# A change to a kernel

A Trainium2 kernel in raw Bass. Each change is traced through the code before it is run; then its result is given, and at the end why.

## The inputs

From the reference program:

~~~python
D_MODEL = 1024
BATCH = 1
SEQ = 512
DEPTH = 2
CHUNK = 64
MEM_LEN = 256
Q_BLOCK = 128
RMS_EPS = 1e-6
NEG_INF = -1e30
FOX_HEAD_DIM = 64
FOX_HEADS = (D_MODEL // 2) // FOX_HEAD_DIM
DIFF_QK_DIM = 64
DIFF_V_DIM = 2 * DIFF_QK_DIM
DIFF_HEADS = (D_MODEL // 2) // DIFF_V_DIM
ATTN_IN_WIDTH = 3 * FOX_HEADS * FOX_HEAD_DIM + FOX_HEADS + DIFF_HEADS * (4 * DIFF_QK_DIM + DIFF_V_DIM)
MLSTM_HEADS = 4
MLSTM_V_DIM = D_MODEL // MLSTM_HEADS
MLSTM_QK_DIM = MLSTM_V_DIM // 2
MLSTM_CONV = 4
MLSTM_IN_WIDTH = 2 * MLSTM_HEADS * MLSTM_QK_DIM + 2 * MLSTM_HEADS * MLSTM_V_DIM + 2 * MLSTM_HEADS
XATTN_HEADS = 4
XATTN_HEAD_DIM = D_MODEL // XATTN_HEADS
D_FF = 256 * math.ceil(8 * D_MODEL / 3 / 256)
FFN_CONV = 3
N_EVEN = (DEPTH + 1) // 2
N_ODD = DEPTH // 2
DEPTH_2 = 1
A_WIDTH = D_MODEL // 2
A_HEAD = 64
A_HEADS = A_WIDTH // A_HEAD
A_DECAY_RANK = 64
A_ICLR_RANK = 64
A_GATE_RANK = 128
GN_EPS = 64e-5
B_WIDTH = D_MODEL // 2
B_BLOCKS = 8
B_BLOCK = B_WIDTH // B_BLOCKS
def setup_inputs(seed=0):
    out = dict(first_inputs(seed))
    for name, value in second_inputs(seed + 1).items():
        if name != "x":
            out[name + "_2"] = value
    return out
def setup_inputs(seed=0):
    import zlib
    import numpy as np
    out = dict(_drawn_inputs(seed))
    spreads = {}
    factors = {'xattn_norm': 8.0,
     'mem_norm': 3.641,
     'diff_lk1': 4.104,
     'diff_lq2': 4.137,
     'mlstm_b_i': 62.53,
     'mlstm_head_norm': 3.059,
     'w2_2': 2.888,
     'a0_2': 3.747,
     'lnx_g_2': 8.0,
     'lnx_b_2': 18.074,
     'b_rgate_2': 26.23,
     'b_igate_2': 6.768,
     'b_rg_2': 8.49,
     'b_re_2': 10.85,
     'g_final_2': 9.606,
     'conv_b_2': 2.695,
     'g_ffn_2': 2.857,
     'b_ada_f_2': 3.122}
    for name, (base, spread) in spreads.items():
        noise = np.random.default_rng([zlib.crc32(name.encode()), seed]).standard_normal(out[name].shape)
        drawn = base * np.exp(spread * noise) if base else spread * noise
        out[name] = __import__('jax').numpy.asarray(drawn.astype(out[name].dtype))
    for name, factor in factors.items():
        out[name] = (out[name] * factor).astype(out[name].dtype)
    return out
~~~

## The kernel

This version passes the check below. Parts that the changes do not touch are left out, as marked.

~~~python
import math
from contextlib import ExitStack
import concourse.bass as bass
import numpy as np
from concourse import mybir
ACT = mybir.ActivationFunctionType
ALU = mybir.AluOpType
AX = mybir.AxisListType
F32 = mybir.dt.float32
F32R = mybir.dt.float32r
I32 = mybir.dt.int32
P = 128
T = 512
D = 1024
# ... lines 15 to 17 left out
HALF = P // 2
# ... lines 19 to 26 left out
FOX_PAIRS = 4
DIFF_HEADS = 4
FOX_HEADS = 8
# ... lines 30 to 33 left out
CHUNK = 64
NCHUNK = T // CHUNK
GROUPS, PER_GROUP, EXPERTS, FE = 4, 8, 32, 256
ROWS_AHEAD = 4
# ... lines 38 to 40 left out
STEPS = MOE_TILES // 2
MAIN_PLACE = tuple(e + e // 2 for e in range(EXPERTS))
MORE_PLACE = tuple(3 * o + 2 for o in range(MORE))
# ... lines 44 to 71 left out
def first_loads(sp, units, skip=0):
# ... lines 73 to 78 left out
    def __init__(self, eng, sem, i=0, per=0):
        self.eng, self.sem, self.base, self.n = eng, sem, i * per, 0
# ... lines 81 to 85 left out
class Core:
    def __init__(self, nc, ctx, A, where):
        self.nc, self.A, self.where = nc, A, where
        self.signals_of = None
        def sb(name, shape, dt=F32):
            return ctx.enter_context(nc.sbuf_tensor(name, shape, dt))
# ... lines 92 to 113 left out
        self.ring = WeightRing(list(slots), list(slots_r), [ctx.enter_context(nc.semaphore(f"weights_ready{s}")) for s in range(SLOTS)])
        self.bank = [ctx.enter_context(nc.psum_tensor(f"bank{b}", [P, 512], F32)) for b in range(8)]
# ... lines 116 to 124 left out
        first = numbers[0]
# ... lines 126 to 131 left out
        sem = lambda name: self.flag(ctx, name)
        sb = lambda name, shape, dt=F32: ctx.enter_context(nc.sbuf_tensor(f"{tag}_{name}", shape, dt))
# ... lines 134 to 148 left out
    nc.tensor.matmul(out, left.hi, right.hi, start=first, stop=False)
    nc.tensor.matmul(out, left.hi, right.lo, start=False, stop=False)
    return nc.tensor.matmul(out, left.lo, right.hi, start=False, stop=last)
def idle_products(g, bank, n):
    for _ in range(n):
        g.nc.tensor.matmul(g.bank[bank][:, 0:P], g.ones[:, :], g.ident[:, :], start=True, stop=True)
# ... lines 155 to 160 left out
        self.g, self.gain, self.shift, self.bank, self.early = g, gain, shift, g.bank[7], early
# ... lines 162 to 364 left out
        self.squared, self.summed, self.rooted, self.inverted, self.wide, self.table = (
            g.flag(ctx, n) for n in ("new_squared", "new_summed", "new_rooted", "new_inverted", "new_wide", "new_table"))
# ... lines 367 to 453 left out
def stage_dense_residual(g, units, coming, src, gate=None, columns=None, gain=None, early=True, prepare=False, moe=None):
# ... lines 455 to 457 left out
    with ExitStack() as ctx:
        sem, sb = g.stage(ctx, f"dense{units.base[0]}")
# ... lines 460 to 475 left out
        def steps(eng, step, between=None):
            def both(i):
# ... lines 478 to 489 left out
        def _(sp):
            def both(i, more=()):
# ... lines 492 to 621 left out
FOX_UNITS = tuple(range(DIFF_HEADS, DIFF_HEADS + FOX_PAIRS))
UNITS = FOX_PAIRS + DIFF_HEADS
# ... lines 624 to 628 left out
VALUES, V_TURNED, HEAD_MEAN = 0, 1, 7
# ... lines 630 to 632 left out
def stage_attention(g, units, coming):
# ... lines 634 to 639 left out
    place = lambda u: u - DIFF_HEADS if u in FOX_UNITS else FOX_PAIRS + u
    STARTS = (0, 32, 64, 96)
    turned_into = lambda u, m: LAST_TURNED if (u, m) == (UNITS - 1, 1) else TURNED
    K = STARTS[-1] + FOX_HEADS
    ROWS = (slice(0, 32 + FOX_HEADS), slice(HALF, K))
    with ExitStack() as ctx:
        sem, sb = g.stage(ctx, "attention")
# ... lines 647 to 673 left out
        later = sb("later", [P, T])
# ... lines 675 to 691 left out
        def _(pe):
# ... lines 693 to 735 left out
            def values(u):
# ... lines 737 to 788 left out
            for t in range(TT):
                mm = nc.tensor.matmul(g.bank[0][0:K, t * P:T], logs[:, t, :], later[:, 0:T - t * P], start=(t == 0), stop=(t == TT - 1),
                                      skip_group_check=True)
            mm.then_inc(sums_done, 1)
            pe.wait_ge(masks_ready, 15)
            for u in range(UNITS):
                more = u + 1 < UNITS
# ... lines 796 to 812 left out
        def _(act):
# ... lines 814 to 859 left out
            low, high, left, right, both = slice(0, HALF), slice(HALF, P), slice(0, HALF), slice(HALF, P), slice(0, P)
# ... lines 861 to 873 left out
            for u in range(UNITS):
                more = u + 1 < UNITS
# ... lines 876 to 914 left out
        def _(dve):
# ... lines 916 to 940 left out
            def split_sums():
                dve.wait_ge(sums_rounded, 1)
                for first in STARTS[1::2]:
                    low = slice(first, first + FOX_HEADS)
# ... lines 945 to 1001 left out
def stage_cross_attention(g, units, coming, layer):
# ... lines 1003 to 1007 left out
    with ExitStack() as ctx:
        sem, sb = g.stage(ctx, f"cross{layer}")
# ... lines 1010 to 1045 left out
        def _(pe):
# ... lines 1047 to 1062 left out
            def values(i, first=False):
# ... lines 1064 to 1276 left out
        sem, sb = g.stage(ctx, f"up{layer}")
# ... lines 1278 to 1364 left out
def stage_mlstm(g, units, coming):
    nc = g.nc
    units.begin()
    H, VD, W = ML_HEADS, 2 * P, 2 * P
    scale = P ** -0.5
    LOW = 32
    K = LOW + H
    with ExitStack() as ctx:
        sem, sb = g.stage(ctx, "mlstm")
# ... lines 1374 to 1401 left out
        later = sb("later", [P, T])
        logs = sb("logs", [P, TT, K])
        gate_z, gate_e, gate_s, gate_s2, gate_p = (sb(f"gate_{n}", [P, TT * H]) for n in ("z", "e", "s", "s2", "p"))
        both, of_head = sb("both", [2 * H, K]), sb("of_head", [K, H])
# ... lines 1406 to 1423 left out
        def _(pe):
# ... lines 1425 to 1443 left out
            def scores(i, kb):
                A, B = (g.bank[6], g.bank[7]) if kb % 2 == 0 else (g.bank[4], g.bank[5])
# ... lines 1446 to 1471 left out
            def first_projections():
# ... lines 1473 to 1493 left out
                for t in range(TT):
                    mm = nc.tensor.matmul(g.bank[6][0:K, t * P:T], logs[:, t, :], later[:, 0:T - t * P], start=False, stop=(t == TT - 1),
                                          skip_group_check=True)
# ... lines 1497 to 1564 left out
        def _(act):
# ... lines 1566 to 1592 left out
            def weights(i, kb):
# ... lines 1594 to 1746 left out
        sem, sb = g.stage(ctx, f"modulation{first}")
        self.g, self.first, self.n, self.ap = g, first, n, g.A["modulation"]
# ... lines 1749 to 1753 left out
        self.c, self.product = pair(g.xn, 0), pair(g.xn, 1)
# ... lines 1755 to 1786 left out
        sb = lambda name, shape: ctx.enter_context(nc.sbuf_tensor(f"rec_{name}", shape, F32))
# ... lines 1788 to 1795 left out
        sb = lambda name, shape: ctx.enter_context(nc.sbuf_tensor(f"rec_{name}", shape, F32))
# ... lines 1797 to 1800 left out
def stage_recurrent_in(g, rec, units, coming):
# ... lines 1802 to 1804 left out
    with ExitStack() as ctx:
        sem, sb = g.stage(ctx, "recurrent_in")
# ... lines 1807 to 1849 left out
        def _(act):
# ... lines 1851 to 1865 left out
            nc.scalar.activation(small[0], small[0], ACT.Exp, scale=-1.0).then_inc(lam_exp, 1)
# ... lines 1867 to 1953 left out
def stage_recurrent_gates(g, rec, rw, units):
# ... lines 1955 to 1960 left out
    with ExitStack() as ctx:
        sem, sb = g.stage(ctx, "recurrent_gates")
        xc_done, xc_read, weights_scaled, low_done, low_ready, up_done, up_read = (
            sem(n) for n in ("xc_done", "xc_read", "weights_scaled", "low_done", "low_ready", "up_done", "up_read"))
# ... lines 1965 to 1968 left out
        low, gate_low = sb("low", [P, T]), sb("gate_low", [P, T])
# ... lines 1970 to 1983 left out
        def _(pe):
            def lows(bank, c0, tiles, last):
                for k in tiles:
                    nc.tensor.matmul(g.bank[bank][:, :], now_w[:, k, c0:c0 + P], g.xn[:, k, :], start=(k == 0), stop=False,
                                     skip_group_check=True)
# ... lines 1989 to 1992 left out
            def up(n):
                _, _, weights, source, _, _ = ups[n]
# ... lines 1995 to 1998 left out
                nc.tensor.matmul(g.bank[RING[n % len(RING)]][:, :], weights, source, start=True, stop=True).then_inc(up_done, 1)
# ... lines 2000 to 2017 left out
            pe.wait_ge(low_ready, 2)
# ... lines 2019 to 2027 left out
            pe.wait_ge(low_ready, 3)
            for n in range(2 * AT, 3 * AT):
                up(n)
        @block.scalar
        def _(act):
# ... lines 2033 to 2036 left out
            for m in range(AT):
                act.wait_ge(xc_read, m + 1)
                nc.scalar.activation(decay[:, m, :], rec.gate_r[:, m, :], ACT.Exp, scale=rec.minus_twice_rate[:, m:m + 1]).then_inc(gates_exp, 1)
# ... lines 2040 to 2044 left out
                nc.scalar.activation(decay[:, m, :], decay[:, m, :], ACT.Sqrt).then_inc(root_done, 1)
            act.wait_ge(low_done, 1)
            for half, f in zip(halves, (ACT.Tanh, ACT.Copy)):
                nc.scalar.activation(low[half, :], g.bank[LOW][half, :], f).then_inc(low_ready, 1)
            for n, (out, m, _, _, f, bias) in enumerate(ups):
# ... lines 2050 to 2055 stand in the diff
        @block.gpsimd
        def _(pool):
            nc.gpsimd.memset(one[:, :], 1.0).then_inc(ones_ready, 1)
            pool.wait_ge(ones_ready, 1)
            nc.gpsimd.memset(one[:, 0:T:CHUNK], 0.0).then_inc(ones_ready, 1)
            for m in range(AT):
                pool.wait_ge(h_ready, m + 1)
                pool.wait_ge(up_read, 2 * m + 2)
                nc.gpsimd.tensor_scalar(rw.y[:, m, :], rec.a[:, m, :], -1.0, g.col("k_a", m), ALU.add, ALU.mult).then_inc(rates_ready, 1)
        @block.vector
        def _(dve):
# ... lines 2067 to 2069 left out
            for j, part in enumerate(halves):
                own.did(nc.vector.tensor_tensor(before_w[:, :, part], now_w[:, :, part], mu(j, HALF), ALU.mult))
# ... lines 2072 to 2118 left out
def stage_rwkv_chunks(g, rec, rw):
    nc = g.nc
    C, PAIRS = CHUNK, AT
    LEVELS = int(math.log2(C))
    UNIT = PAIRS * C
    TWO = range(2)
    ROUNDS = NCHUNK // 2
    both = [slice(h * HALF, (h + 1) * HALF) for h in range(2)]
    with ExitStack() as ctx:
        sem, sb = g.stage(ctx, "chunks")
        S = [sb(f"S{p}", [P, PAIRS, C]) for p in TWO]
# ... lines 2130 to 2134 left out
        def carve(*shape):
            n = int(np.prod(shape))
            i = next(i for i, place in enumerate(places) if place.shape[1] >= n)
            here, places[i] = places[i][:, 0:n], places[i][:, n:]
            if len(shape) == 2:
                return here.rearrange("p (a n) -> p a n", n=C)
            return here.rearrange("p (a b n) -> p a b n", b=shape[1], n=C)
        chunks = []
        for p in TWO:
            w = Chunk()
            w.al = carve(LEVELS, PAIRS, C)
            w.ars = [carve(PAIRS, 2, C) for _ in TWO]
            w.Mb, w.Mk = carve(PAIRS, 2, C), carve(PAIRS, 2, C)
            w.bk = carve(2, PAIRS, C)
            w.dl, w.en, w.epv = (carve(PAIRS, C) for _ in range(3))
            w.eps = [carve(PAIRS, C) for _ in TWO]
            w.bt, w.kt, w.vt = (carve(PAIRS, C) for _ in range(3))
            w.vs = carve(PAIRS, C)
# ... lines 2153 to 2158 stand in the diff
                sem(f"{n}{p}") for n in ("level_ready", "w_done", "w_ready", "z_done", "zt_done", "inverse_step"))
            w.rhs_done, w.rhs_ready, w.u_done, w.u_ready, w.y_done, w.y_ready, w.s_done = (
                sem(f"{n}{p}") for n in ("rhs_done", "rhs_ready", "u_done", "u_ready", "y_done", "y_ready", "s_done"))
            chunks.append(w)
        s_added, s_ready, passed = sem("s_added"), sem("s_ready"), sem("passed")
        block = ctx.enter_context(nc.Block())
        eye = g.cols("eye", C)
        tri = g.cols("tri", 2 * C).rearrange("p (a b) -> p a b", b=C)
        level = lambda l: g.cols("levels", LEVELS * C)[:, l * C:(l + 1) * C]
        spread = lambda m: m.unsqueeze(1).broadcast_to([P, PAIRS, *m.shape[1:]])
        wide = lambda b: g.bank[b][:, 0:UNIT].rearrange("p (a b) -> p a b", b=C)
        now = lambda a, i, p: a[:, :, bass.ds(i * 2 * C + p * C, C)]
        steps = 2 * LEVELS - 1
        rate = -math.exp(-0.5)
        @block.scalar
        def _(act):
            def inverse_decay(i, p, w):
                after(act, w.scaled, 4 * i)
                nc.scalar.activation(w.en, now(rw.L, i, p), ACT.Exp, scale=-rate).then_inc(w.exps_ready, 1)
            def decay(i, p, w):
                after(act, s_ready, 2 * i - 3 + p if i >= 2 else 0)
                nc.scalar.activation(w.eps[i % 2], now(rw.L, i, p), ACT.Exp, scale=rate).then_inc(w.exps_ready, 1)
            def decay_ahead(i, w):
                act.wait_ge(w.diff_ready, i + 1)
                nc.scalar.activation(w.epv, w.dl, ACT.Exp, scale=rate).then_inc(w.exps_ready, 1)
# ... lines 2184 to 2187 left out
            for i in range(ROUNDS):
                for p, w in enumerate(chunks):
                    act.wait_ge(w.pairs_done, 4 * i + 3)
                    nc.scalar.activation(w.bk.rearrange("p a b n -> p (a b n)"), g.bank[(2, 7)[p]][:, :], ACT.Copy).then_inc(w.tokens_read, 1)
                    act.wait_ge(w.pairs_done, 4 * i + 4)
                    nc.scalar.activation(w.vs, wide(3), ACT.Copy).then_inc(w.tokens_read, 1)
                for l in range(1, LEVELS):
                    for w in chunks:
                        act.wait_ge(w.w_done, LEVELS * i + l + 1)
                        nc.scalar.activation(w.Wt, wide(w.w_bank), ACT.Copy).then_inc(w.w_ready, 1)
                    if i + 1 < ROUNDS and l <= 2:
                        inverse_decay(i + 1, l - 1, chunks[l - 1])
                        decay(i + 1, l - 1, chunks[l - 1])
                    if i + 1 < ROUNDS and l == 3:
                        for w in chunks:
                            decay_ahead(i + 1, w)
                for p, w in enumerate(chunks):
                    act.wait_ge(w.rhs_done, i + 1)
                    nc.scalar.activation(w.rhs, wide(7), ACT.Copy).then_inc(w.rhs_ready, 1)
# ... lines 2207 to 2213 stand in the diff
                for p, w in enumerate(chunks):
                    after(pool, w.pairs_done, 4 * i)
                    nc.gpsimd.tensor_copy(w.vt, now(rec.v, i, p)).then_inc(w.v_copied, 1)
            copy_values(0)
            for i in range(ROUNDS):
                for w in chunks:
                    pool.wait_ge(w.pairs_read, 2 * i + 1)
                    nc.gpsimd.tensor_tensor(w.al[:, 0, :, :], w.Mb[:, :, 0, :], spread(level(0)), ALU.mult).then_inc(w.level_ready, 1)
                for l in range(1, LEVELS):
                    for w in chunks:
                        nc.gpsimd.tensor_tensor(w.al[:, l, :, :], w.Mb[:, :, 0, :], spread(level(l)), ALU.mult).then_inc(w.level_ready, 1)
# ... lines 2225 to 2227 left out
        def _(dve):
            def difference(i, p, w):
                after(dve, w.exps_ready, 3 * i)
                nc.vector.tensor_tensor(w.dl, now(rw.L, i, p), now(rec.ell, i, p), ALU.subtract).then_inc(w.diff_ready, 1)
            def scale_keys(i, p, w):
                after(dve, w.pairs_done, 4 * i - 1)
                dve.wait_ge(w.exps_ready, 3 * i + 2)
                nc.vector.tensor_tensor(w.bt, now(rw.b, i, p), w.en, ALU.mult).then_inc(w.scaled, 1)
                nc.vector.tensor_tensor(w.kt, now(rec.k, i, p), w.en, ALU.mult).then_inc(w.scaled, 1)
            def scale_queries(i, p, w):
                after(dve, w.y_done, i - 1)
                nc.vector.tensor_tensor(w.ars[i % 2][:, :, 1, :], now(rec.r, i, p), w.eps[i % 2], ALU.mult).then_inc(w.scaled, 1)
                dve.wait_ge(w.exps_ready, 3 * i + 3)
                nc.vector.tensor_tensor(w.ars[i % 2][:, :, 0, :], now(rw.nkk, i, p), w.epv, ALU.mult).then_inc(w.scaled, 1)
            nc.vector.memset(S[0][:, :, :], 0.0).then_inc(s_added, 1)
            for p, w in enumerate(chunks):
                difference(0, p, w)
            for p, w in enumerate(chunks):
                scale_keys(0, p, w)
                scale_queries(0, p, w)
            for i in range(ROUNDS):
                for w in chunks:
                    for j, m in enumerate((w.Mb, w.Mk)):
# ... lines 2251 to 2261 stand in the diff
                            dve.wait_ge(w.z_done, (LEVELS - 2) * i + l)
                            dve.wait_ge(w.inverse_step, steps * i + 2 * l)
                            nc.vector.tensor_tensor(w.M, wide(w.z_bank), w.M, ALU.add).then_inc(w.inverse_step, 1)
                        dve.wait_ge(w.zt_done, (LEVELS - 1) * i + l)
                        nc.vector.tensor_tensor(w.MT, wide(w.zt_bank), w.MT, ALU.add).then_inc(w.inverse_step, 1)
                    if i + 1 < ROUNDS:
                        if l == 1:
                            for p, w in enumerate(chunks):
                                difference(i + 1, p, w)
                        if l in (2, 3):
                            scale_keys(i + 1, l - 2, chunks[l - 2])
                        if l == 4:
                            for p, w in enumerate(chunks):
                                scale_queries(i + 1, p, w)
                for p, w in enumerate(chunks):
# ... lines 2277 to 2283 stand in the diff
        def _(pe):
            def product(bank, left, right, width=C):
                for n in range(PAIRS):
# ... lines 2287 to 2292 stand in the diff
                    pe.wait_ge(w.scaled, 4 * i + 4)
                    for j, left in enumerate((w.bt, w.kt)):
                        if p == 1:
# ... lines 2296 to 2301 stand in the diff
                                mm = nc.tensor.matmul(g.bank[(2, 7)[p]][h, (j * PAIRS + n) * C:(j * PAIRS + n + 1) * C], src[h, n, :],
                                                      g.ident[h, h], start=True, stop=True)
                    mm.then_inc(w.pairs_done, 1)
# ... lines 2305 to 2311 stand in the diff
                    product(3, lambda h, n: w.vt[h, n, :], lambda h, n: g.ident[h, h]).then_inc(w.pairs_done, 1)
                for p, w in enumerate(chunks):
                    pe.wait_ge(w.level_ready, LEVELS * i + 1)
                    if p == 1:
                        pe.wait_ge(w.pairs_read, 2 * i + 2)
# ... lines 2317 to 2359 stand in the diff
    W = 2 * P
    MEAN, VAR, BONUS, WIDE = (4, 5, 6, 7), 4, (5, 6, 7, 3), (5, 6, 7, 4)
    with ExitStack() as ctx:
        sem, sb = g.stage(ctx, "merge")
# ... lines 2364 to 2372 left out
        rk, sq, std, inv = rw.nkk, rw.b, g.std, g.rstd
        sig, merged = rw.L, rec.rkv[:, 0:KT, :]
# ... lines 2375 to 2394 left out
        def _(pe):
# ... lines 2396 to 2405 left out
            def values(i, first=False):
# ... lines 2407 to 2418 left out
            for m in range(AT):
                nc.tensor.matmul(g.bank[MEAN[m]][:, :], g.head_sum[:, :], rw.y[:, m, :], start=True, stop=True).then_inc(mean_done, 1)
# ... lines 2421 to 2444 left out
        def _(act):
# ... lines 2446 to 2471 left out
            for m in range(AT):
                act.wait_ge(centred, m + 1)
                nc.scalar.activation(sq[:, m, :], rw.y[:, m, :], ACT.Square).then_inc(squared, 1)
# ... lines 2475 to 2514 left out
        def _(dve):
# ... lines 2516 to 2535 left out
            for m in range(AT):
                own.wait()
                v.tensor_tensor(g.mix[:, m, :], rw.y[:, m, :], rec.gate[:, m, :], ALU.mult).then_inc(mix_ready, 1)
# ... lines 2539 to 2551 left out
class Experts:
    UP, DOWN = 4 * 2 * FE, D
    def __init__(self, nc, ctx, g, A, rkv):
        sb = lambda name, shape, dt=F32: ctx.enter_context(nc.sbuf_tensor(f"moe_{name}", shape, dt))
        sem = lambda name: ctx.enter_context(nc.semaphore(f"moe_{name}"))
# ... lines 2557 to 2560 left out
        self.more_up, self.more_down = sb("more_up", [P, 2, MORE], I32), sb("more_down", [P, MORE], I32)
# ... lines 2562 to 2576 left out
        self.w_up, self.w_down = A["experts_up"], A["experts_down"]
    def gather(self, pool, n):
        pool.indirect_dma_start(out=self.gather_rows[n % ROWS_AHEAD], out_offset=None, in_=self.rows,
                                in_offset=bass.IndirectOffsetOnAxis(ap=self.token[:, n:n + 1], axis=0),
                                bounds_check=T - 1, oob_is_err=False).then_inc(self.gathered[n % ROWS_AHEAD], 16)
    def load_up(self, sp, e):
        for s in range(2):
            sp.dma_start(self.main_ups[e % 4][s], self.w_up[(2 * e + s) * P:(2 * e + s + 1) * P, :]).then_inc(self.up_ready[e % 4], 16)
    def load_down(self, sp, e):
        for j in range(2):
            sp.dma_start(self.main_downs[e % 4][j], self.w_down[e * P:(e + 1) * P, j * D:(j + 1) * D]).then_inc(self.down_ready[e % 4], 16)
def stage_router(g, moe):
    nc = g.nc
    LOGITS = GROUPS + EXPERTS
    with ExitStack() as ctx:
        sem, sb = g.stage(ctx, "router")
# ... lines 2593 to 2600 left out
        top, first, total = sb("top", [P, TT]), sb("first", [P, TT]), sb("total", [P, TT])
# ... lines 2602 to 2607 left out
        second = sb("second", [P, TT])
        hot = sb("hot", [P, 2, TT, EXPERTS])
        both = sb("both", [P, TT, EXPERTS])
        earlier = sb("earlier", [P, P])
        more, more_start = sb("more", [P, EXPERTS]), sb("more_start", [P, EXPERTS])
# ... lines 2613 to 2619 left out
        place = sb("place", [P, STEPS])
# ... lines 2621 to 2674 left out
        def _(act):
# ... lines 2676 to 2682 left out
            nc.scalar.activation(exps[:, :, :], exps[:, :, :], ACT.Exp).then_inc(exp_done, 1)
            act.wait_ge(to_exp, 2)
            nc.scalar.activation(second[:, :], second[:, :], ACT.Exp).then_inc(exp_done, 1)
        @block.vector
        def _(dve):
# ... lines 2688 to 2715 left out
            v.tensor_tensor(second[:, :], best[:, 1, :], best[:, 0, :], ALU.subtract).then_inc(to_exp, 1)
# ... lines 2717 to 2719 left out
            v.tensor_tensor(both[:, :, :], hot[:, 0, :, :], hot[:, 1, :, :], ALU.add).then_inc(chosen, 1)
# ... lines 2721 to 2756 left out
            do(v.scalar_tensor_tensor(place[:, :], g.bank[7][:, 0:STEPS], -1.0, empty[:, :], ALU.add, ALU.add))
            do(v.tensor_copy(moe.pair[:, :], place[:, :]))
# ... lines 2759 to 2764 left out
def after(eng, semaphore, count):
    if not isinstance(count, int) or count > 0:
        eng.wait_ge(semaphore, count)
def stage_experts(g, moe, out_ap):
# ... lines 2769 to 2771 left out
    main_at, more_at = ({place: i for i, place in enumerate(places)} for places in (MAIN_PLACE, MORE_PLACE))
    main_step, more_step = [p // 2 for p in MAIN_PLACE], [p // 2 for p in MORE_PLACE]
    with ExitStack() as ctx:
        sem, sb = g.stage(ctx, "experts")
# ... lines 2776 to 2782 stand in the diff
        back_turned, back_read = sem("back_turned"), sem("back_read")
        down_done, out_read_act, out_read_dve = sem("down_done"), sem("out_read_act"), sem("out_read_dve")
# ... lines 2785 to 2791 stand in the diff
        diagonals, tile_turned, added = sem("diagonals"), sem("tile_turned"), sem("added")
        tile_squared, meaned, rooted, inverted, scaled, final_act, final_dve, stored, table = (
            sem(n) for n in ("tile_squared", "meaned", "rooted", "inverted", "scaled", "final_act", "final_dve", "stored", "root_table"))
        pairs = moe.pair_rows.rearrange("(t p c) n -> t p (c n)", p=P, c=2)
# ... lines 2796 to 2799 left out
        inverse = [moe.slots[4 + t][:, 2 * D + P:2 * D + 2 * P] for t in range(TT)]
        x_of = [g.x[:, :, t * P:(t + 1) * P] for t in range(TT)]
        y_of = [g.mix[:, :, t * P:(t + 1) * P] for t in range(TT)]
        silu, act_in, back = sb("silu", [P, FE]), sb("act", [P, FE]), sb("back", [P, 2, P])
# ... lines 2804 to 2814 stand in the diff
                sp.dma_start(pair_rows[t], pairs[t]).then_inc(loaded[t], 16)
            for t in range(TT):
                sp.wait_ge(final_act, t + 1)
                sp.wait_ge(final_dve, t + 1)
                sp.dma_start(out_ap[:, :, t * P:(t + 1) * P], g.mix[:, :, t * P:(t + 1) * P]).then_inc(stored, 16)
            sp.wait_ge(stored, 16 * TT)
        @block.gpsimd
# ... lines 2822 to 2832 stand in the diff
                                             bounds_check=EXPERTS * P - 1, oob_is_err=False).then_inc(more_down_ready[o % 2], 16)
            for n in range(1, ROWS_AHEAD):
                moe.gather(nc.gpsimd, n)
            for here in more_ups:
                nc.gpsimd.memset(here, 0.0).then_inc(cleared, 1)
            pool.wait_ge(cleared, len(more_ups))
# ... lines 2839 to 2845 left out
            for n in range(STEPS):
# ... lines 2847 to 2849 left out
                for o in range(MORE - 1):
                    if more_step[o] == n + 1:
# ... lines 2852 to 2854 left out
                nc.gpsimd.indirect_dma_start(out=moe.pair_rows, out_offset=bass.IndirectOffsetOnAxis(ap=moe.pair[:, n:n + 1], axis=0),
                                             in_=out[n % 2], in_offset=None,
                                             bounds_check=2 * T - 1, oob_is_err=False).then_inc(scattered[n % 2], 16)
                for o in range(MORE - 2):
                    if more_step[o] == n:
                        pool.wait_ge(down_done, 2 * n + 2)
# ... lines 2861 to 2864 left out
        def _(pe):
            def turn(n):
                pe.wait_ge(gathered[n % ROWS_AHEAD], 16 * (n // ROWS_AHEAD) + 16)
                after(pe, turn_read_act, n)
                after(pe, turn_read_dve, n)
# ... lines 2870 to 2874 left out
            def up(n):
                pe.wait_ge(turn_read_act, n + 1)
                pe.wait_ge(turn_read_dve, n + 1)
                weights, more = [], None
                for place in (2 * n, 2 * n + 1):
                    if place in main_at:
                        e = main_at[place]
                        pe.wait_ge(moe.up_ready[e % 4], 32 * (e // 4) + 32)
# ... lines 2883 to 2892 stand in the diff
                    if k == KT // 2 - 1:
                        mm.then_inc(up_half_done, 1)
                mm.then_inc(up_done, 1)
            def turn_back(n):
# ... lines 2897 to 2900 left out
            def down(n):
                pe.wait_ge(back_read, n + 1)
                after(pe, out_read_act, n)
                after(pe, out_read_dve, n)
                weights = []
                for place in (2 * n, 2 * n + 1):
                    if place in main_at:
                        e = main_at[place]
                        pe.wait_ge(moe.down_ready[e % 4], 32 * (e // 4) + 32)
                        weights.append(moe.main_downs[e % 4])
                    else:
                        o = more_at[place]
                        pe.wait_ge(more_down_ready[o % 2], 16 * (o // 2) + 16)
                        weights.append([moe.more_downs[o % 2][:, j * D:(j + 1) * D] for j in range(2)])
                for h in range(2):
# ... lines 2916 to 2919 left out
                    mm.then_inc(down_done, 1)
# ... lines 2921 to 2957 left out
        def _(act):
# ... lines 2959 to 2962 left out
            def read_up(n):
                act.wait_ge(up_done, n + 1)
# ... lines 2965 to 2969 left out
            for n in range(STEPS):
# ... lines 2971 to 2974 left out
                act.wait_ge(down_done, 2 * n + 1)
# ... lines 2976 to 3001 left out
        def _(dve):
# ... lines 3003 to 3006 left out
            def product(n):
                dve.wait_ge(silu_done, n + 1)
                after(dve, back_turned, n)
                nc.vector.tensor_tensor(act_in[:, :], silu[:, :], g.bank[2 + n % 2][:, FE:2 * FE], ALU.mult).then_inc(product_done, 1)
# ... lines 3011 to 3029 left out
            for n in range(STEPS):
# ... lines 3031 to 3037 left out
                dve.wait_ge(down_done, 2 * n + 2)
# ... lines 3039 to 3084 left out
def lay_out(v):
# ... lines 3086 to 3101 left out
    for l in range(2):
# ... lines 3103 to 3105 left out
        up = v["ffn_w_up"][l]
# ... lines 3107 to 3126 left out
def lay_out_second(v, a, table):
# ... lines 3128 to 3145 left out
    first = by_partition(side(v["w1_2"][0], v["a1_2"][0], v["g1_2"][0]))
# ... lines 3147 to 3151 left out
    second = side(lower(v["w2_2"][0]), upper(v["a2_2"][0]), v["g2_2"][0], diagonal(v["w_rgate_2"][0]), diagonal(v["w_igate_2"][0]))
# ... lines 3153 to 3157 left out
def lay_out_experts(v, a, table):
# ... lines 3159 to 3169 left out
    up = [side(v["w1e_2"][0][e], v["w3e_2"][0][e]) for e in range(EXPERTS)]
# ... lines 3171 to 3176 left out
def build(nc, A, where, out):
    with ExitStack() as ctx:
        g = Core(nc, ctx, A, where)
        U = {name: Units(g.ring, A[name]) for name in A if name.startswith("w_")}
# ... lines 3181 to 3193 left out
        with ExitStack() as kept:
            with ExitStack() as inner:
# ... lines 3196 to 3198 left out
                rw = Rwkv(rec)
# ... lines 3200 to 3206 left out
def kernel(**inputs):
# ... lines 3208 to 3211 left out
    A = {name: nc.dram_tensor(f"in_{name}", a.shape, mybir.dt.from_np(a.dtype), kind="ExternalInput").ap()
# ... lines 3213 to 3219 left out
~~~

## The check

Each version is built for the chip and then run in the instruction-level simulator with its race detector on. The run must end, and the outputs must be finite and agree with the reference within bounds. A version can fail by a data race, a semaphore race, a deadlock, NaN or inf, wrong values, a read of memory that it has not written, or a refusal by the build. The simulator fills memory that was never written with NaN and refuses most reads of bytes that still belong to an earlier tile. The race detector takes semaphore waits and drains, with what follows from them, as order. Queue order serves between TensorE's matmuls and transposes, except in the row-tile case below; on another engine it does not order a compute instruction's write after an earlier compute instruction's read, whatever the distance. It also counts as data races, when nothing orders them, two engines on one PSUM bank and 32-partition quadrant, reads included; two matmuls from different row tiles of one tiling mode into one bank and quadrant; and two Pool instructions in which different Q7 cores both read or both write the same 16 partitions, the cores being counted from each operand's start partition. A wait on an engine's compute instruction covers its earlier compute instructions. Most reads of SBUF or PSUM bytes last written under another tensor's name are refused, padding included.

## Change 1, to the kernel above

~~~diff
--- before.py
+++ after.py
@@ -2050,6 +2050,8 @@
                 if n == 2 * AT:
                     act.wait_ge(low_done, 2)
                     nc.scalar.activation(gate_low[:, :], g.bank[GATE_LOW][:, :], ACT.Sigmoid).then_inc(low_ready, 1)
+                    act.wait_ge(low_ready, 3)
+                    nc.scalar.activation(low[:, 0:1], gate_low[:, 0:1], ACT.Exp)
                 act.wait_ge(up_done, n + 1)
                 more = {} if bias is None else {"bias": g.col(bias, m)}
                 nc.scalar.activation(out[:, m, :], g.bank[RING[n % len(RING)]][:, :], f, **more).then_inc(up_read, 1)
@@ -2153,6 +2155,7 @@
             w.M, w.MT, w.Wt = (carve(PAIRS, C) for _ in range(3))
             w.rhs, w.U = (carve(PAIRS, C) for _ in range(2))
             w.w_bank, w.z_bank, w.zt_bank = ((4, 5, 6), (0, 1, 2))[p]
+            w.s_bank, w.y_bank = ((6, 5), (2, 3))[p]
             w.diff_ready, w.exps_ready, w.scaled, w.v_copied, w.pairs_done, w.pairs_read, w.tokens_read = (
                 sem(f"{n}{p}") for n in ("diff_ready", "exps_ready", "scaled", "v_copied", "pairs_done", "pairs_read", "tokens_read"))
             w.level_ready, w.w_done, w.w_ready, w.z_done, w.zt_done, w.inverse_step = (
@@ -2207,7 +2210,7 @@
                     act.wait_ge(w.u_done, i + 1)
                     nc.scalar.activation(w.U, wide(4), ACT.Copy).then_inc(w.u_ready, 1)
                     act.wait_ge(w.y_done, i + 1)
-                    nc.scalar.activation(now(rw.y, i, p), wide((5, 3)[p]), ACT.Copy).then_inc(w.y_ready, 1)
+                    nc.scalar.activation(now(rw.y, i, p), wide(w.y_bank), ACT.Copy).then_inc(w.y_ready, 1)
         @block.gpsimd
         def _(pool):
             def copy_values(i):
@@ -2251,11 +2254,14 @@
                         dve.wait_ge(w.pairs_done, 4 * i + j + 1)
                         nc.vector.tensor_tensor(m, g.bank[j][:, :].rearrange("p (a b n) -> p a b n", b=2, n=C),
                                                 spread(tri), ALU.mult).then_inc(w.pairs_read, 1)
-                for w in chunks:
-                    dve.wait_ge(w.level_ready, LEVELS * i + 1)
-                    nc.vector.tensor_tensor(w.MT, w.al[:, 0, :, :], spread(eye), ALU.add).then_inc(w.inverse_step, 1)
-                    dve.wait_ge(w.w_done, LEVELS * i + 1)
-                    nc.vector.tensor_tensor(w.M, wide(w.w_bank), spread(eye), ALU.add).then_inc(w.inverse_step, 1)
+                for p, w in enumerate(chunks):
+                    for first in ((True, False) if p == 0 else (False, True)):
+                        if first:
+                            dve.wait_ge(w.level_ready, LEVELS * i + 1)
+                            nc.vector.tensor_tensor(w.MT, w.al[:, 0, :, :], spread(eye), ALU.add).then_inc(w.inverse_step, 1)
+                        else:
+                            dve.wait_ge(w.w_done, LEVELS * i + 1)
+                            nc.vector.tensor_tensor(w.M, wide(w.w_bank), spread(eye), ALU.add).then_inc(w.inverse_step, 1)
                 for l in range(1, LEVELS):
                     for w in chunks:
                         if l < LEVELS - 1:
@@ -2277,7 +2283,7 @@
                     dve.wait_ge(w.s_done, i + 1)
                     dve.wait_ge(s_added, 2 * i + p + 1)
                     later = S[1 - p][:, :, :]
-                    nc.vector.tensor_tensor(later, wide(6), S[p][:, :, :], ALU.add).then_inc(s_added, 1)
+                    nc.vector.tensor_tensor(later, wide(w.s_bank), S[p][:, :, :], ALU.add).then_inc(s_added, 1)
                     dve.wait_ge(s_added, 2 * i + p + 2)
                     nc.vector.tensor_tensor(later, later, w.eps[i % 2][:, :, C - 1:C].broadcast_to([P, PAIRS, C]), ALU.mult).then_inc(s_ready, 1)
         @block.tensor
@@ -2287,6 +2293,28 @@
                     for h in both:
                         mm = nc.tensor.matmul(g.bank[bank][h, n * width:(n + 1) * width], left(h, n), right(h, n), start=True, stop=True)
                 return mm
+            OPENS, CLOSES = "opens", "closes"
+            STATE, VALUES, UPDATES = "state", "values", "updates"
+            def part(bank, left, right, place=None):
+                for n in range(PAIRS):
+                    for h in both:
+                        mm = nc.tensor.matmul(g.bank[bank][h, n * C:(n + 1) * C], left(h, n), right(h, n),
+                                              start=(place == OPENS and n == 0), stop=(place == CLOSES), skip_group_check=True)
+                return mm
+            def values_part(bank, mask, w):
+                return part(bank, lambda h, n: mask[h, n, 0, :], lambda h, n: w.vs[h, n, :], OPENS)
+            def state_part(bank, w, ar, state):
+                return part(bank, lambda h, n: ar[h, n, 0, :], lambda h, n: state[h, n, :], CLOSES)
+            def token_part(w, j, right, place):
+                return part(w.s_bank, lambda h, n: w.bk[h, j, n, :], lambda h, n: right[h, n, :], place)
+            def output_part(w, i, state, which):
+                ar = w.ars[i % 2]
+                if which == STATE:
+                    return part(w.y_bank, lambda h, n: state[h, n, :], lambda h, n: ar[h, n, 1, :], OPENS)
+                if which == VALUES:
+                    return part(w.y_bank, lambda h, n: w.vs[h, n, :], lambda h, n: w.Mk[h, n, 1, :])
+                return part(w.y_bank, lambda h, n: w.U[h, n, :], lambda h, n: w.Mb[h, n, 1, :], CLOSES)
+            idle_products(g, 3, 10)
             for i in range(ROUNDS):
                 for p, w in enumerate(chunks):
                     ar = w.ars[i % 2]
@@ -2296,6 +2324,8 @@
                             pe.wait_ge(chunks[0].pairs_read, 2 * i + j + 1)
                         product(j, lambda h, n: left[h, n, :], lambda h, n: ar[h, n, :, :].rearrange("p a b -> p (a b)"), 2 * C)\
                             .then_inc(w.pairs_done, 1)
+                    if p == 0:
+                        pe.wait_ge(s_added, 2 * i + 1)
                     for j, src in enumerate((w.bt, w.kt)):
                         for n in range(PAIRS):
                             for h in both:
@@ -2305,7 +2335,6 @@
                     if p == 0:
                         for chunk in chunks:
                             after(pe, chunk.y_ready, i)
-                        pe.wait_ge(s_added, 2 * i + 1)
                     else:
                         pe.wait_ge(chunks[0].tokens_read, 2 * i + 2)
                     pe.wait_ge(w.v_copied, i + 1)
@@ -2317,43 +2346,44 @@
                         pe.wait_ge(w.tokens_read, 2 * i + 2)
                     product(w.w_bank, lambda h, n: w.al[h, 0, n, :], lambda h, n: eye[h, :]).then_inc(w.w_done, 1)
                 for l in range(1, LEVELS):
-                    for w in chunks:
+                    for p, w in enumerate(chunks):
                         pe.wait_ge(w.level_ready, LEVELS * i + l + 1)
-                        pe.wait_ge(w.inverse_step, steps * i + 2 * l)
+                        pe.wait_ge(w.inverse_step, steps * i + 2 * l - (1 if l == 1 and p == 1 else 0))
                         product(w.w_bank, lambda h, n: w.al[h, l, n, :], lambda h, n: w.M[h, n, :]).then_inc(w.w_done, 1)
-                    for w in chunks:
+                    if l == LEVELS - 1:
+                        pe.wait_ge(chunks[1].tokens_read, 2 * i + 2)
+                        after(pe, s_ready, 2 * i)
+                        values_part(7, chunks[0].Mk, chunks[0])
+                        state_part(7, chunks[0], chunks[0].ars[i % 2], S[0]).then_inc(chunks[0].rhs_done, 1)
+                    for p, w in enumerate(chunks):
+                        if l == 1 and p == 1:
+                            pe.wait_ge(w.inverse_step, steps * i + 2)
                         pe.wait_ge(w.w_ready, (LEVELS - 1) * i + l)
                         if l < LEVELS - 1:
                             product(w.z_bank, lambda h, n: w.MT[h, n, :], lambda h, n: w.Wt[h, n, :]).then_inc(w.z_done, 1)
                         product(w.zt_bank, lambda h, n: w.Wt[h, n, :], lambda h, n: w.MT[h, n, :]).then_inc(w.zt_done, 1)
-                for p, w in enumerate(chunks):
-                    ar = w.ars[i % 2]
-                    pe.wait_ge(w.tokens_read, 2 * i + 2)
-                    pe.wait_ge(w.pairs_read, 2 * i + 2)
-                    after(pe, s_ready, 2 * i + p)
-                    for n in range(PAIRS):
-                        for h in both:
-                            out = g.bank[7][h, n * C:(n + 1) * C]
-                            nc.tensor.matmul(out, w.Mk[h, n, 0, :], w.vs[h, n, :], start=True, stop=False)
-                            mm = nc.tensor.matmul(out, ar[h, n, 0, :], S[p][h, n, :], start=False, stop=True)
-                    mm.then_inc(w.rhs_done, 1)
-                    pe.wait_ge(w.rhs_ready, i + 1)
-                    pe.wait_ge(w.inverse_step, steps * (i + 1))
-                    product(4, lambda h, n: w.MT[h, n, :], lambda h, n: w.rhs[h, n, :]).then_inc(w.u_done, 1)
-                    pe.wait_ge(w.u_ready, i + 1)
-                    for n in range(PAIRS):
-                        for h in both:
-                            out = g.bank[6][h, n * C:(n + 1) * C]
-                            nc.tensor.matmul(out, w.bk[h, 0, n, :], w.U[h, n, :], start=True, stop=False)
-                            mm = nc.tensor.matmul(out, w.bk[h, 1, n, :], w.vs[h, n, :], start=False, stop=True)
-                    mm.then_inc(w.s_done, 1)
-                    for n in range(PAIRS):
-                        for h in both:
-                            out = g.bank[(5, 3)[p]][h, n * C:(n + 1) * C]
-                            nc.tensor.matmul(out, S[p][h, n, :], ar[h, n, 1, :], start=True, stop=False)
-                            nc.tensor.matmul(out, w.U[h, n, :], w.Mb[h, n, 1, :], start=False, stop=False)
-                            mm = nc.tensor.matmul(out, w.vs[h, n, :], w.Mk[h, n, 1, :], start=False, stop=True)
-                    mm.then_inc(w.y_done, 1)
+                first, second = chunks
+                pe.wait_ge(first.rhs_ready, i + 1)
+                pe.wait_ge(first.inverse_step, steps * (i + 1))
+                product(4, lambda h, n: first.MT[h, n, :], lambda h, n: first.rhs[h, n, :]).then_inc(first.u_done, 1)
+                output_part(first, i, S[0], STATE)
+                output_part(first, i, S[0], VALUES)
+                token_part(first, 1, first.vs, OPENS)
+                pe.wait_ge(first.u_ready, i + 1)
+                token_part(first, 0, first.U, CLOSES).then_inc(first.s_done, 1)
+                output_part(first, i, S[0], UPDATES).then_inc(first.y_done, 1)
+                values_part(7, second.Mk, second)
+                pe.wait_ge(second.inverse_step, steps * (i + 1))
+                token_part(second, 1, second.vs, OPENS)
+                pe.wait_ge(s_ready, 2 * i + 1)
+                state_part(7, second, second.ars[i % 2], S[1]).then_inc(second.rhs_done, 1)
+                output_part(second, i, S[1], STATE)
+                pe.wait_ge(second.rhs_ready, i + 1)
+                product(4, lambda h, n: second.MT[h, n, :], lambda h, n: second.rhs[h, n, :]).then_inc(second.u_done, 1)
+                output_part(second, i, S[1], VALUES)
+                pe.wait_ge(second.u_ready, i + 1)
+                token_part(second, 0, second.U, CLOSES).then_inc(second.s_done, 1)
+                output_part(second, i, S[1], UPDATES).then_inc(second.y_done, 1)
 def stage_finish_merge(g, rec, rw, units, coming):
     nc = g.nc
     units.begin()
@@ -2776,7 +2806,7 @@
         cleared, passed = sem("cleared"), sem("passed")
         gathered, scattered = moe.gathered, [sem(f"scattered{b}") for b in range(2)]
         rows_step, more_rows = sem("rows_step"), sem("more_rows")
-        more_up_ready, more_down_ready = ([sem(f"more_{what}_ready{i}") for i in range(2)] for what in ("up", "down"))
+        more_up_ready, more_down_ready = ([sem(f"more_{what}_ready{i}") for i in range(n)] for what, n in (("up", 3), ("down", 2)))
         up_half_done = sem("up_half_done")
         turned, turn_read_act, turn_read_dve = sem("turned"), sem("turn_read_act"), sem("turn_read_dve")
         up_done, silu_done, product_done = sem("up_done"), sem("silu_done"), sem("product_done")
@@ -2785,7 +2815,7 @@
         rows = moe.gather_rows
         ended = g.memn[:, 0:2, :].rearrange("p a (o e) -> p (a o) e", e=EXPERTS)
         which, row = g.memn[:, 2, 0:MORE], g.memn[:, 2, MORE:2 * MORE]
-        more_ups = [sb(f"more_up{s}", [P, moe.UP])[:, :] for s in range(2)]
+        more_ups = [sb(f"more_up{s}", [P, moe.UP])[:, :] for s in range(3)]
         xt = [g.mix[:, 4 + 2 * i:6 + 2 * i, :].rearrange("p a (k n) -> p (a k) n", n=P) for i in range(2)]
         out = [g.memn[:, 4 * b:4 * b + 4, :].rearrange("p a n -> p (a n)") for b in range(2)]
         loaded = [sem(f"loaded{t}") for t in range(TT)]
@@ -2804,11 +2834,15 @@
         block = ctx.enter_context(nc.Block())
         @block.sync
         def _(sp):
-            for e in range(4, EXPERTS):
-                sp.wait_ge(up_done, main_step[e - 4] + 1)
-                moe.load_up(sp, e)
-                sp.wait_ge(down_done, 2 * main_step[e - 4] + 2)
-                moe.load_down(sp, e)
+            for n in range(main_step[EXPERTS - 5] + 2):
+                for e in range(4, EXPERTS):
+                    if main_step[e - 4] == n:
+                        sp.wait_ge(up_done, n + 1)
+                        moe.load_up(sp, e)
+                for e in range(4, EXPERTS):
+                    if main_step[e - 4] == n - 1:
+                        sp.wait_ge(down_done, 2 * (n - 1) + 2)
+                        moe.load_down(sp, e)
             for b in range(2):
                 sp.wait_ge(scattered[b], 16 * STEPS // 2)
             for t in range(TT):
@@ -2822,11 +2856,13 @@
         def _(pool):
             def load_more_up(o):
                 for s in range(2):
-                    if o > 0:
-                        pool.wait_ge((up_half_done, up_done)[s], more_step[o - 1] + 1)
-                    nc.gpsimd.indirect_dma_start(out=more_ups[s], out_offset=None, in_=moe.w_up,
+                    if s == 0 and o > 1:
+                        pool.wait_ge(up_done, more_step[o - 2] + 1)
+                    if s == 1 and o > 0:
+                        pool.wait_ge(up_half_done, more_step[o - 1] + 1)
+                    nc.gpsimd.indirect_dma_start(out=more_ups[(2 * o + s) % 3], out_offset=None, in_=moe.w_up,
                                                  in_offset=bass.IndirectOffsetOnAxis(ap=moe.more_up[:, s, o:o + 1], axis=0),
-                                                 bounds_check=2 * EXPERTS * P - 1, oob_is_err=False).then_inc(more_up_ready[s], 16)
+                                                 bounds_check=2 * EXPERTS * P - 1, oob_is_err=False).then_inc(more_up_ready[(2 * o + s) % 3], 16)
             def load_more_down(o):
                 nc.gpsimd.indirect_dma_start(out=moe.more_downs[o % 2], out_offset=None, in_=moe.w_down,
                                              in_offset=bass.IndirectOffsetOnAxis(ap=moe.more_down[:, o:o + 1], axis=0),
@@ -2883,10 +2919,11 @@
                         weights.append(moe.main_ups[e % 4])
                     else:
                         more = more_at[place]
-                        weights.append(more_ups)
+                        weights.append([more_ups[(2 * more + s) % 3] for s in range(2)])
                 for k in range(KT):
                     if k % 4 == 0 and more is not None:
-                        pe.wait_ge(more_up_ready[k // 4], 16 * more + 16)
+                        q = 2 * more + k // 4
+                        pe.wait_ge(more_up_ready[q % 3], 16 * (q // 3) + 16)
                     for half, w in zip(halves, weights):
                         mm = nc.tensor.matmul(g.bank[2 + n % 2][half, :], xt[n % 2][:, k, half],
                                               w[k // 4][:, k % 4 * 2 * FE:(k % 4 + 1) * 2 * FE], start=(k == 0), stop=(k == KT - 1))
~~~

### Trace

1. The diff, in order.
- Gates, ACT: a wait on `low_ready` 3, then an Exp from `gate_low[:, 0:1]` into `low[:, 0:1]`.
- Chunks: new `s_bank`, `y_bank` = (6, 5) for p=0 and (2, 3) for p=1. ACT reads `w.y_bank`.
- DVE: chunk 1 makes M before MT, and the state sum reads `w.s_bank`.
- PE: `part` and its helpers, ten idle products in bank 3, the `s_added` wait moved earlier, one relaxed `inverse_step` wait, and the tail rewritten (banks 2 to 7).
- Experts: three `more_ups` buffers and three semaphores, loads indexed by 2o+s modulo 3, and the SP weight loads regrouped by step.

2. Is `low` still being read when Exp overwrites a column? At n = 2·AT = 8, iteration 7 has already done `act.wait_ge(up_done, n + 1)`, that is 8, so the PE has finished ups 0..7. Ups 8..11 come after `pe.wait_ge(low_ready, 3)`, the count that `gate_low` raises. The Exp's own input is ACT's previous output, and the wait for 3 covers it. The `ups` tuple is not printed; the waits point to `gate_low` as the source from 8 on. The suspicion closes.

3. Does `part` start accumulation correctly? `start=(place == OPENS and n == 0)` fires once for h=0 (partitions 0–63) and once for h=1 (64–127). The Trainium skill's PSUM page states that a first matmul clears the bits of the whole bank over the quadrants written, and that later matmuls overwrite clear columns and add on set ones. So n=1..3 of the opening part overwrite, and the next part adds on all 256 columns. Both starts touch disjoint quadrants. Nothing else starts in banks 5, 6, 7, 2 or 3 between an opening and its closing: the second chunk's bank 7 group is interrupted only by bank 2, and its banks 2 and 3 groups only by banks 7 and 4. CLOSES stops all four n.

4. Who last read each bank before its group opens?
- First chunk, bank 6 (its zt) and bank 5 (its z): DVE reads end with `first.inverse_step` = steps·(i+1), waited before `product(4, …)`.
- Second chunk, bank 2 (its zt): `second.inverse_step` is waited just before `token_part(second, 1, …)`.
- Bank 3: ACT's read of the transposed values is `tokens_read` 2i+2 of chunk 1, waited before the first w product.
- Bank 7, first: the same tokens wait. Bank 7, second: `first.rhs_ready`.
- Bank 4: `w_ready` for level 5 before the first U; `first.u_ready` before the second U.

5. Next round's reuse. Bank 2 now holds the second state sum, and chunk 0's transposes write bank 2 first. `s_added` is 1 after the memset and 2i+1 when round i starts; `pe.wait_ge(s_added, 2 * i + 1)` now stands ahead of those transposes. For i=1 it needs 3: memset, p=0, p=1, so DVE has read bank 2. Banks 5 and 3 are covered by `y_ready` before the bank 3 product. Bank 6 is next written as zt, later than that. Banks 0 and 1 saw their last reads under `w_ready` and `second.inverse_step`.

6. Removed waits. `pairs_read` 2i+2 for chunk 0 is waited when chunk 1's pair products run (j=1), and for chunk 1 before its w product. `tokens_read` of chunk 1 covers chunk 0's copies, since ACT issues them earlier. So `Mk`, `vs` and `bk` are ready for the early `values_part`. `S[0]` needs `s_ready` 2i, kept by `after`; at i=0 the `s_added` 1 covers the memset. `S[1]` needs `s_ready` 2i+1, waited before `state_part` of the second. `U` parts follow `u_ready`.

7. Are S and `ars` overwritten while read? DVE writes `S[1]` after `first.s_done`, and the earlier PE reads of `S[1]` are a round back. It writes `S[0]` after `second.s_done`, which follows the first chunk's STATE part and state part on the PE. `scale_queries(i+1)` writes the other half of `ars` under `y_done` ≥ i, raised by UPDATES, the last reader.

8. DVE reorder with numbers, round 0. Chunk 1: M gives `inverse_step` 1, MT gives 2. PE at l=1 waits 2−1 = 1 and reads only M; its write to bank 0 follows DVE's read of bank 0, which is that same M instruction. Before z and zt at l=1, p=1, it waits 2, so MT is there. Chunk 0 keeps MT then M, with wait 2. At l=2 both need 4, and DVE has made 2+2. At l=5 DVE skips M: total 2+8+1 = 11 = steps. Correct.

9. Deadlock in the new order? First rhs at l=5 needs `s_ready` 2i, set at the end of DVE's previous round. ACT reaches its rhs copy after the level-5 W copies, whose `w_done` precede it on the PE. The tail runs rhs, U, y of the first and then of the second, matching ACT's order; `s_ready` 2i+1 needs only `first.s_done`. No cycle.

10. Idle products: bank 3 columns 0–127, same engine as the next writer of that bank, operands `ones` and `ident` as in the existing helper. Whether a stage's block ends in a barrier is not printed.

11. Expert buffers. q = 2o+s: o=0 → 0,1; o=1 → 2,0; o=2 → 1,2; o=3 → 0,1. For s=0 the prior tenant is q−3 = 2(o−2)+1, the upper half of o−2, closed by `up_done` of that step. For s=1 it is 2(o−1), the lower half of o−1, closed by `up_half_done`. PE waits sem q%3 for 16·(q//3)+16: q=3 → 32 on sem 0, its second load. Two loads of one semaphore never overlap, since the later is issued after PE consumed the earlier. All three buffers are cleared, with `len(more_ups)` = 3 waited. The growth is 8 KiB per partition; the total cannot be formed.

12. SP regrouping. `main_step` = 0,0,1,2,3,3,4,5…; `main_step[27]` = 20, so n runs 0..21: ups to 20, downs to n−1 = 20, all 28 experts. Slot order per e%4 is kept. An up load of step n queues behind `down_done` for step n−2, and its weights serve step n+3, so PE is not blocked by it. Each load keeps its own reuse wait.

13. Weighing: no fault was found. The riskiest new access is the second state sum in bank 2, closed by the `s_added` wait moved before chunk 0's transposes and by `second.inverse_step`. What remains is SBUF space for the third buffer and the unprinted Pool lines. The forecast is a pass.

Verdict before the run: it passes the check (chance of passing: 80 in 100).

### Result

The version passed the check. It also gave the right result on a Trainium2 chip.

## Why change 1 passed

A near version failed with a semaphore race:

~~~text
SemaphoreRace: PE (I-15260) waits for semaphore $125 more_up_ready0 >= 16, which can be met by Pool (I-14800) (incremented it to 16) and also by Pool (I-14824) (incremented it to 32): on hardware the wait may pass after either.
~~~

From that version to this one:

~~~diff
--- before.py
+++ after.py
@@ -2807,5 +2807,5 @@
         gathered, scattered = moe.gathered, [sem(f"scattered{b}") for b in range(2)]
         rows_step, more_rows = sem("rows_step"), sem("more_rows")
-        more_up_ready, more_down_ready = ([sem(f"more_{what}_ready{i}") for i in range(2)] for what in ("up", "down"))
+        more_up_ready, more_down_ready = ([sem(f"more_{what}_ready{i}") for i in range(n)] for what, n in (("up", 3), ("down", 2)))
         up_half_done = sem("up_half_done")
         turned, turn_read_act, turn_read_dve = sem("turned"), sem("turn_read_act"), sem("turn_read_dve")
@@ -2863,5 +2863,5 @@
                     nc.gpsimd.indirect_dma_start(out=more_ups[(2 * o + s) % 3], out_offset=None, in_=moe.w_up,
                                                  in_offset=bass.IndirectOffsetOnAxis(ap=moe.more_up[:, s, o:o + 1], axis=0),
-                                                 bounds_check=2 * EXPERTS * P - 1, oob_is_err=False).then_inc(more_up_ready[s], 16)
+                                                 bounds_check=2 * EXPERTS * P - 1, oob_is_err=False).then_inc(more_up_ready[(2 * o + s) % 3], 16)
             def load_more_down(o):
                 nc.gpsimd.indirect_dma_start(out=moe.more_downs[o % 2], out_offset=None, in_=moe.w_down,
@@ -2923,5 +2923,6 @@
                 for k in range(KT):
                     if k % 4 == 0 and more is not None:
-                        pe.wait_ge(more_up_ready[k // 4], 16 * more + 16)
+                        q = 2 * more + k // 4
+                        pe.wait_ge(more_up_ready[q % 3], 16 * (q // 3) + 16)
                     for half, w in zip(halves, weights):
                         mm = nc.tensor.matmul(g.bank[2 + n % 2][half, :], xt[n % 2][:, k, half],
~~~

The place that could most easily have broken is the completion count of the expert loads. With three buffers, `if s == 0 and o > 1` lets the o=1, s=0 load go out with no wait while the o=0, s=0 load may still be in flight.

The near version kept `more_up_ready[s]`, so both loads raised semaphore 0. Its message shows this: the PE wait for `more_up_ready0 >= 16` could be met by Pool I-14800 (to 16) or I-14824 (to 32). These are likely the s=0 loads of o=0 and o=1.

Here `more_up_ready[(2 * o + s) % 3]` gives each buffer its own count. Semaphore 0's next load is q=3 (o=1, s=1), held by `pool.wait_ge(up_half_done, more_step[o - 1] + 1)`, which PE raises only after its wait for 16. For semaphore 1, q=4 is held by `up_done` of `more_step[0]`; for semaphore 2, q=5 by `up_half_done` of `more_step[1]`. PE's `16 * (q // 3) + 16` matches.

The rule behind the message, for DMA increments like these: an increment that a wait did not count must be ordered after the wait or after the increments that the wait counted. The Trainium skill's DMA page agrees: two DMAs in flight on one semaphore can fill each other's count, hence one semaphore per in-flight slot. On a chip the near version could read a half-loaded buffer; not run there.

The trace in hindsight. Step 11 decided it: "the later is issued after PE consumed the earlier".

- Step 4, "waited before the first w product": false. That wait stands under `if p == 1`, so it precedes chunk 1's w product, the second one; the bank 3 group still comes later.
- Step 7, "raised by UPDATES, the last reader": false. UPDATES reads `U` and `Mb`; the last `ars` reader is the STATE part, earlier on PE, so the wait still covers it.
- Step 3, "only by banks 7 and 4": false. Bank 2's group is also interrupted by bank 3, and bank 3's by bank 2; different banks, so harmless.

Steps 2, 10, 11 and 13 leaned on left-out lines (the `ups` tuple, the stage end, space, Pool lines). The pass settles space and those orders for the simulator; the chip run gave right results.

To carry over. When a change goes from two DMA buffers to three and drops a wait before a load, check that the completion semaphores follow the buffers, and, where the consumer waits for each load's count by itself and not for the total of several, that each semaphore's next load is issued only after the consumer's wait on the one before, or after that one's completion.
